# A change to a kernel

A Trainium2 kernel in raw Bass. Each change is traced through the code before it is run; then its result is given, and at the end why.

## The inputs

From the reference program:

~~~python
D_MODEL = 1024
BATCH = 1
SEQ = 1024
DEPTH = 2
HEAD_DIM = 64
N_GROUPS = 4
MIX_W = N_GROUPS * HEAD_DIM
N_BRANCH = 4
CONV_W = 3
Q_LORA = 256
KV_LORA = 128
QK_NOPE = 64
QK_ROPE = 32
QK_HEAD = QK_NOPE + QK_ROPE
V_HEAD = 64
Q_BLOCK = 128
SG_CHUNK = 128
RET_CHUNK = 128
D_FF = 2816
N_EXPERTS = 8
TOP_K = 2
D_FF_EXPERT = 3584
N_DENSE = (DEPTH + 1) // 2
N_MOE = DEPTH // 2
ROPE_THETA = 10000.0
EPS = 1e-6
IN_SIZES = (MIX_W, MIX_W, MIX_W, Q_LORA, KV_LORA, QK_ROPE, MIX_W, MIX_W, MIX_W, MIX_W, MIX_W, MIX_W, N_BRANCH * D_MODEL)
D_IN = 9 * MIX_W + Q_LORA + KV_LORA + QK_ROPE + N_BRANCH * D_MODEL
kernel_name = 'hybrid_gated_mixers_moe_trunk'
~~~

The reference program's inputs, by name, type and shape:

~~~text
x: float32 [1, 1024, 1024]
c: float32 [1, 1024]
positions: int32 [1, 1024]
norm1_g: float32 [2, 1024]
norm2_g: float32 [2, 1024]
ada_w: float32 [2, 1024, 6144]
ada_b: float32 [2, 6144]
w_in: float32 [2, 1024, 6816]
conv_w: float32 [2, 3, 256]
cq_g: float32 [2, 256]
w_uq: float32 [2, 256, 384]
ckv_g: float32 [2, 128]
w_ukv: float32 [2, 128, 512]
qn_g: float32 [2, 96]
kn_g: float32 [2, 96]
gv_g: float32 [2, 4, 64]
w_s: float32 [2, 4, 128, 128]
b_s: float32 [2, 4, 128]
ret_g: float32 [2, 4, 64]
w_branch: float32 [2, 4, 256, 1024]
w_o: float32 [2, 1024, 1024]
ffn_w1: float32 [1, 1024, 2816]
ffn_w3: float32 [1, 1024, 2816]
ffn_w2: float32 [1, 2816, 1024]
router_w: float32 [1, 1024, 8]
router_b: float32 [1, 8]
moe_w1: float32 [1, 8, 1024, 3584]
moe_w3: float32 [1, 8, 1024, 3584]
moe_w2: float32 [1, 8, 3584, 1024]
~~~

## The kernel

This version passes the check below. Parts that the changes do not touch are left out, as marked.

~~~python
from collections import namedtuple
from contextlib import ExitStack, contextmanager
import numpy as np
import concourse.bass as bass
from concourse import mybir
F32 = mybir.dt.float32
F32R = mybir.dt.float32r
I32 = mybir.dt.int32
U32 = mybir.dt.uint32
ACT = mybir.ActivationFunctionType
ALU = mybir.AluOpType
AX = mybir.AxisListType
ds = bass.ds
P = 128
D = 1024
S = 1024
DEPTH = 2
KT = D // P
HALF = 512
NHALF = S // HALF
ST = S // P
HD = 64
NG = 4
MIX = NG * HD
NBR = 4
QL = 256
QKN = 64
QKR = 32
QK = QKN + QKR
FF = 2816
FT = FF // P
NE = 8
# ... lines 33 to 35 left out
TWO_PI = 2.0 * np.pi
C_B, C_C, C_X, C_CQ, C_CKV, C_KR = 0, 256, 512, 768, 1024, 1152
C_SU, C_SV, C_RQ, C_RK, C_RV, C_RG, C_GATE = 1184, 1440, 1696, 1952, 2208, 2464, 2720
(K_ID, K_ONE, K_BLK, K_PRET, K_PMLA, K_NEG, K_TRI, K_LOW) = [P * i for i in range(8)]
# ... lines 40 to 42 left out
K_CD = K_QDEC + 2 * P
K_FRET = K_CD + 2
K_FMLA = K_FRET + 1
K_ITEM = K_FMLA + 1
K_EXP = K_ITEM + 1
K_EPS = K_EXP + NE
K_N = K_EPS + 1
def constants():
# ... lines 51 to 75 left out
    def freq(half):
        return (f(10000.0) ** (-np.arange(half, dtype=f) / f(half))).astype(f)
    c[:, K_FRET] = np.tile(freq(HD // 2), P // (HD // 2))
    c[:, K_FMLA] = np.tile(freq(QKR // 2), P // (QKR // 2))
    c[:, K_ITEM] = i
# ... lines 81 to 86 stand in the diff
@contextmanager
def phase(nc, *names):
    with ExitStack() as stack:
# ... lines 90 to 94 left out
def looped(eng, n, body):
    if n > 1:
        with eng.Fori(0, n - 1) as i:
            body(i, False)
    body(n - 1, True)
def two_pi_parts():
# ... lines 101 to 108 left out
class Memory:
    def __init__(self, nc, stack):
# ... lines 111 to 113 left out
        self.at = {}
        ps = stack.enter_context(nc.psum_tensor("banks", [P, 8, HALF], F32))
        self.ps = ps
        KB = 1024
        o = 0
        self.const = self.place("const", [P, K_N], F32, o)
        o += 9 * KB
        self.small = self.place("small", [P, S_END], F32, o)
        o += KB + KB // 2
        R = o
        self.R = R
# ... lines 125 to 131 left out
        self.table = self.place("rope_tables", [P, 4, S], F32, R + 88 * KB)
# ... lines 133 to 136 left out
        self.w_uq = self.place("w_uq_sb", [P, QL // P, NG * QK], F32, LP)
        self.w_ukv = self.place("w_ukv_sb", [P, NG * (QKN + HD)], F32, LP + 3 * KB)
        self.bs = self.place("bs_sb", [P, 2, P], F32, LP + 5 * KB)
# ... lines 140 to 145 stand in the diff
S_ADA = 0
S_A = S_ADA + DEPTH * 6 * KT
S_COND = S_A + DEPTH * 2 * KT
S_VEC = S_COND + KT
(V_BIAS, V_NORM, V_CW, V_CQ, V_CKV, V_QN, V_KN, V_GV, V_RET, V_N) = (0, 48, 64, 70, 72, 73, 74, 75, 77, 79)
S_END = S_VEC + DEPTH * V_N
def pack_vectors(inp):
    def cols(v):
# ... lines 154 to 161 left out
    return np.ascontiguousarray(np.concatenate(parts, axis=1))
# ... lines 163 to 166 left out
def w_load(sp, s, m, j, b, src, kt=KT):
    sp.wait_ge(s.lo_ready, j + 1)
    sp.dma_start(m.w_raw[b][:, 0:kt, :], src).then_inc((s.raw0, s.raw1)[b], 16)
def w_round(act, s, m, j, r, b, kt=KT):
    act.wait_ge((s.raw0, s.raw1)[b], 16 * r + 16)
    act.wait_ge(s.mm_done, j + 1)
    act.activation(m.w_hi[b][:, 0:kt, :], m.w_raw[b][:, 0:kt, :], ACT.Copy).then_inc(s.hi_ready, 1)
def w_rest(pool, s, m, j, b, kt=KT):
    pool.wait_ge(s.hi_ready, j + 1)
    pool.tensor_tensor(m.w_lo[b][:, 0:kt, :], m.w_raw[b][:, 0:kt, :], m.w_hi[b][:, 0:kt, :].bitcast(F32),
                       ALU.subtract).then_inc(s.lo_ready, 1)
# ... lines 178 to 181 left out
def h_block(pe, m, b, bank, split=None):
    for half in range(NHALF):
        tok = slice(half * HALF, (half + 1) * HALF)
        for k in range(KT):
            if split is not None and half == 0:
                pe.wait_ge(split, k + 1)
            last = mm3(pe, m.ps[:, bank + half, :], m.w_hi[b][:, k, :], m.w_lo[b][:, k, :],
                       m.h_hi[:, k, tok], m.h_lo[:, k, tok], k == 0, k == KT - 1)
# ... lines 190 to 270 stand in the diff
                for k in range(1, KT):
# ... lines 272 to 311 stand in the diff
    with phase(nc, "p_in", "ws_in", "turned", "masked") as (block, s):
        @block.sync
        def _(sp):
# ... lines 315 to 323 left out
        def _(pe):
            pe.wait_ge(s.ws_in, 16)
            for g in range(NG):
                last = pe.transpose(m.ps[:, 0, P * g:P * g + P], ws[:, g, :], cst[:, K_ID:K_ID + P])
            last.then_inc(s.turned, 1)
        @block.vector
        def _(dve):
            dve.wait_ge(s.turned, 1)
            for g in range(NG):
                dve.tensor_tensor(m.ws_t[:, g, :], m.ps[:, 0, P * g:P * g + P], cst[:, K_TRI:K_TRI + P], ALU.mult).then_inc(s.masked, 1)
def norm_phase(nc, m, l, split):
    cst = m.const
    sq = [m.place(f"n_sq{l}{b}", [P, S], F32, m.Z0 + 4096 * b) for b in range(2)]
    rstd = m.place(f"n_rstd{l}", [P, 2, HALF], F32, m.Z0 + 8192)
# ... lines 338 to 340 left out
    with phase(nc, "squared", "summed", "root", "inv", "scaled", "hi", "lo") as (block, s):
# ... lines 342 to 362 left out
        def _(dve):
# ... lines 364 to 370 left out
            for k in range(KT):
# ... lines 372 to 375 left out
                dve.scalar_tensor_tensor(out=tmp[k % 3][:, :], in0=m.x[:, k, :], scalar=m.small[:, A + k:A + k + 1],
                                         in1=rstd[:, :, :].rearrange("p a b -> p (a b)"), op0=ALU.mult, op1=ALU.mult
                                         ).then_inc(s.scaled, 1)
                if split and k:
                    rest(k - 1)
            if split:
# ... lines 382 to 458 stand in the diff
                    dve.wait_ge(s.lo, k - 2)
                dve.scalar_tensor_tensor(out=tmp[k % 3][:, :], in0=m.x[:, k, :], scalar=m.small[:, A + k:A + k + 1],
                                         in1=rstd[:, :, :].rearrange("p a b -> p (a b)"), op0=ALU.mult, op1=ALU.mult
                                         ).then_inc(s.scaled, 1)
# ... lines 463 to 474 stand in the diff
    with phase(nc, "raw0", "raw1", "hi_ready", "lo_ready", "mm_done", "copied") as (block, s):
        @block.sync
        def _(sp):
            with sp.Fori(0, n2) as i:
                for b in range(2):
                    w_load(sp, s, m, 2 * i + b, b, w_view(w, col + P * (2 * i + b)))
        @block.scalar
        def _(act):
            with act.Fori(0, n2) as i:
                for b in range(2):
                    w_round(act, s, m, 2 * i + b, i, b)
        @block.gpsimd
        def _(pool):
            credit_pool(pool, s)
            with pool.Fori(0, n2) as i:
                for b in range(2):
                    w_rest(pool, s, m, 2 * i + b, b)
# ... lines 492 to 516 left out
def conv_lora_phase(nc, m, l):
    cst = m.const
    sq = m.place(f"l_sq{l}", [P, 3, S], F32, m.W0)
    rstd = m.place(f"l_rstd{l}", [P, HALF], F32, m.W0 + 12288)
    with phase(nc, "u", "acc", "y0", "squared", "summed", "root", "inv", "spread", "done") as (block, s):
        @block.scalar
        def _(act):
            act.activation(sq[:, :, :].rearrange("p t n -> p (t n)"), zt(m, 6, 3), ACT.Square).then_inc(s.squared, 1)
            act.wait_ge(s.summed, 1)
            for q, n in ((0, QL), (1, P)):
                r = slice(2 * GR * q, 2 * GR * (q + 1))
                act.activation(rstd[r, :], m.ps[r, 0, :], ACT.Sqrt, bias=cst[r, K_EPS:K_EPS + 1], scale=1.0 / n).then_inc(s.root, 1)
# ... lines 529 to 542 left out
        def _(pool):
            for t in range(2):
                pool.tensor_tensor(zt(m, 2 + t), zt(m, 2 + t), zt(m, 4 + t), ALU.mult).then_inc(s.u, 1)
            for t in range(2):
                pool.wait_ge(s.acc, 3 * t + 3)
                pool.tensor_tensor(m.ys[:, t, :], zt(m, 4 + t), zt(m, t), ALU.mult).then_inc(s.y0, 1)
# ... lines 549 to 567 left out
def qk_phase(nc, m, l):
    cst = m.const
    qk = [m.place(f"qk{l}{n}", [P, 2, S], F32, m.Z0 + 8192 * n if n < 3 else m.W0) for n in range(NG)]
    sq = [m.place(f"qk_sq{l}", [P, 2, S], F32, m.W0 + 8192), m.place(f"qk_sq_b{l}", [P, 2, S], F32, m.Z0 + 8192 * 5)]
    rstd = m.place(f"qk_rstd{l}", [P, HALF], F32, m.W0 + 16384)
    sined = m.ys[:, 4:6, :]
    R = slice(QKN, QK)
# ... lines 575 to 666 left out
    cst = m.const
    v1 = m.place(f"v_ones{l}", [P, ST, NG, P], F32, m.YS4)
    inv = [m.place(f"attn_inv{l}{b}", [P, P], F32, m.Z0 + 4096 * 10 + 512 * b) for b in range(2)]
# ... lines 670 to 672 left out
    steps = [(n, i) for n in range(NG) for i in range(ST)]
    N = len(steps)
    wv = m.w_ukv[:, :].rearrange("p (h c) -> p h c", h=NG)[:, :, QKN:QKN + HD]
    scale = float(QK) ** -0.5
# ... lines 677 to 780 left out
    cst = m.const
    vt = m.place(f"sg_vt{l}", [P, ST, MIX], F32, m.W0)
    sq = m.place(f"sg_sq{l}", [P, 2 * S], F32, m.W0 + 8192)
    rstd = m.place(f"sg_rstd{l}", [P, 2 * S], F32, m.W0 + 16384)
    sine = m.ys[:, 6:8, :]
# ... lines 786 to 826 left out
        def _(pool):
            for t in range(4):
                pool.wait_ge(s.rot_turned, t + 1)
                pool.tensor_tensor(zt(m, 4 + t), zt(m, 4 + t), m.table[:, 0, :], ALU.mult).then_inc(s.cosed, 1)
# ... lines 831 to 856 left out
def retention_phases(nc, m, l):
    cst = m.const
    KB = 1024
# ... lines 860 to 865 left out
    sq = m.place(f"rt_sq{l}", [P, 2 * S], F32, m.Z0 + 16 * KB)
    rstd = m.place(f"rt_rstd{l}", [P, 2 * S], F32, m.Z0 + 24 * KB)
    with phase(nc, "qd", "k_turned", "v_turned", "kd_in", "v_in", "kv", "state", "scored", "decayed", "o", "o_in") as (block, s):
        @block.tensor
        def _(pe):
# ... lines 871 to 879 left out
            for c in range(ST - 1):
# ... lines 881 to 884 left out
                for h in range(NG):
                    rows = slice(HD * (h % 2), HD * (h % 2) + HD)
                    cols = slice(HD * h, HD * h + HD)
# ... lines 888 to 953 left out
    with phase(nc, "mean", "centred", "squared", "summed", "root", "inv", "scaled", "done") as (block, s):
# ... lines 955 to 964 left out
        def _(act):
            act.wait_ge(s.centred, 1)
            act.activation(sq[:, :], out[:, :], ACT.Square).then_inc(s.squared, 1)
            act.wait_ge(s.summed, 1)
            act.activation(rstd[:, :], m.ps[:, 4:8, :].rearrange("p a n -> p (a n)"), ACT.Sqrt, bias=cst[:, K_EPS:K_EPS + 1],
                           scale=1.0 / HD).then_inc(s.root, 1)
        @block.vector
        def _(dve):
# ... lines 973 to 978 left out
            for t in range(2):
# ... lines 980 to 983 left out
                dve.tensor_tensor(m.ys[:, 6 + t, :], sq[:, S * t:S * t + S], zt(m, 10 + t), ALU.mult).then_inc(s.done, 1)
def gate_phase(nc, m, a, l):
    KB = 1024
    merged = m.place(f"merged{l}", [P, KT, S], F32, m.Z0)
# ... lines 988 to 994 stand in the diff
                for n in range(NBR):
# ... lines 996 to 1001 stand in the diff
            def step(mt, last):
                for n in range(NBR):
                    if not (last and n == NBR - 1):
                        w_round(act, s, m, NBR * mt + n + 1, 2 * mt + (n + 1) // 2, (n + 1) % 2)
# ... lines 1006 to 1011 left out
        def _(pool):
            credit_pool(pool, s)
            with pool.Fori(0, KT) as mt:
                for n in range(NBR):
                    w_rest(pool, s, m, NBR * mt + n, n % 2)
        @block.tensor
        def _(pe):
            credit_pe(pe, s)
            with pe.Fori(0, KT) as mt:
                for n in range(NBR):
# ... lines 1022 to 1026 left out
                    for half in range(NHALF):
                        for k in range(2):
                            last = pe.matmul(m.ps[:, 4 * b + 2 + half, :], wb[b][:, k, :],
                                             m.ys[:, 2 * n + k, half * HALF:(half + 1) * HALF], start=(k == 0), stop=(k == 1))
                    last.then_inc(s.mm_done, 1)
# ... lines 1032 to 1037 stand in the diff
                    b = n % 2
                    dve.wait_ge(s.sig_ready, NBR * mt + n + 1)
                    prod = m.ps[:, 4 * b + 2:4 * b + 4, :].rearrange("p a n -> p (a n)")
                    if n == 0:
                        dve.tensor_tensor(dst, sig[b][:, :], prod, ALU.mult).then_inc(s.summed, 1)
                    else:
                        dve.tensor_tensor(sig[b][:, :], sig[b][:, :], prod, ALU.mult).then_inc(s.gated, 1)
# ... lines 1045 to 1055 stand in the diff
                sp.wait_ge(s.added, k + 3)
                sp.dma_start(a.xs[P * k:P * k + P, :], m.x[:, k, :]).then_inc(s.stored, 16)
            for b in range(2):
                w_load(sp, s, m, b, b, w_view(w, P * b))
# ... lines 1060 to 1076 left out
        def _(pool):
            credit_pool(pool, s)
            for b in range(2):
                w_rest(pool, s, m, b, b)
            for j in range(2, KT):
                w_rest(pool, s, m, j, j % 2)
# ... lines 1083 to 1088 stand in the diff
                h_block(pe, m, j % 2, 2 * (j % 2), s.m_lo if j == 0 else None).then_inc(s.mm_done, 1)
        @block.vector
        def _(dve):
            dve.sem_inc(s.added, 2)
# ... lines 1093 to 1098 stand in the diff
                dve.scalar_tensor_tensor(out=m.x[:, j, :], in0=m.ps[:, 2 * (j % 2):2 * (j % 2) + 2, :].rearrange("p a n -> p (a n)"),
                                         scalar=m.small[:, G1 + j:G1 + j + 1], in1=m.x[:, j, :], op0=ALU.mult,
                                         op1=ALU.add).then_inc(s.added, 1)
def ffn_phases(nc, m, a, l):
    KB = 1024
    hid_hi = m.place(f"hid_hi{l}", [P, FT, HALF], F32R, m.R + 88 * KB)
    hid_lo = m.place(f"hid_lo{l}", [P, FT, HALF], F32R, m.R + 132 * KB)
# ... lines 1106 to 1122 stand in the diff
                    w_round(act, s, m, b, 0, b)
                def step(i, last):
                    for c in range(2):
# ... lines 1126 to 1134 left out
            def _(pool):
                credit_pool(pool, s)
                with pool.Fori(0, FT) as f:
                    for b in range(2):
# ... lines 1139 to 1145 stand in the diff
                        for b in range(2):
                            pe.wait_ge(s.lo_ready, 4 * i + 2 * c + b + 3)
                            for k in range(KT):
# ... lines 1149 to 1156 stand in the diff
                        f = 2 * i + c
                        dve.wait_ge(s.silu, f + 1)
                        dve.wait_ge(s.mm_done, 2 * f + 4)
                        dve.tensor_tensor(hid_f[c][:, :], act_t[c][:, :], m.ps[:, 2 * c + 1, :], ALU.mult).then_inc(s.hid, 1)
                        dve.wait_ge(s.hid, f + 3)
                        dve.tensor_scalar(hid_hi[:, ds(f, 1), :], hid_f[c][:, :].rearrange("p (o n) -> p o n", o=1), 1.0, None,
                                          ALU.mult).then_inc(s.hid_hi, 1)
# ... lines 1164 to 1169 stand in the diff
                for j in range(KT):
                    c = j % 2
                    if j >= 2:
# ... lines 1173 to 1184 left out
            def _(act):
                for j in range(KT):
                    c = j % 2
                    for q, (k0, k1) in enumerate(parts):
                        w_round(act, s, m, 3 * j + q, (3 * j + q) // 2, (c + q) % 2, k1 - k0)
            @block.gpsimd
            def _(pool):
                credit_pool(pool, s)
                with pool.Fori(0, KT // 2) as i:
                    for c in range(2):
                        for q, (k0, k1) in enumerate(parts):
                            w_rest(pool, s, m, 6 * i + 3 * c + q, (c + q) % 2, k1 - k0)
# ... lines 1197 to 1218 left out
ITEM = 256
# ... lines 1220 to 1224 left out
def moe_memory(m):
    KB = 1024
    R = m.R
# ... lines 1228 to 1233 left out
def route_phase(nc, m, a, l):
    cst = m.const
# ... lines 1236 to 1245 left out
    mx, sm, inv, tw = (m.place(n, [P, ST], F32, big + 2560 + 32 * i) for i, n in enumerate(("r_mx", "r_sm", "r_inv", "r_tw")))
    cnt, off, nch, end, beg, c0, c1, hot, val = (m.place(n, [P, NE], F32, big + 2688 + 32 * i) for i, n in enumerate(
# ... lines 1248 to 1286 left out
        def _(act):
            for t in range(ST):
                act.wait_ge(s.turned, t + 1)
                act.activation(m.hrow[:, t, :], m.ps[:, 2 * (t % 2):2 * (t % 2) + 2, :].rearrange("p a n -> p (a n)"), ACT.Copy).then_inc(s.h_in, 1)
            act.wait_ge(s.shifted, 1)
            act.activation(pr[:, :, :], lg[:, :, :], ACT.Exp).then_inc(s.exped, 1)
# ... lines 1293 to 1295 left out
            def chain(ins):
                nonlocal n
                n += 1
                ins.then_inc(s.step, 1)
                dve.wait_ge(s.step, n)
# ... lines 1301 to 1358 left out
        def _(dve):
            dve.memset(zero[:, :, :], 0.0).then_inc(s.zeroed, 1)
        @block.sync
        def _(sp):
            sp.wait_ge(s.zeroed, 1)
            sp.dma_start(a.rows[SLOTS:SLOTS + ITEM, :].rearrange("(t p) n -> p t n", p=P), zero[:, :, :]).then_inc(s.filled, 16)
            sp.wait_ge(s.filled, 16)
        @block.gpsimd
        def _(pool):
            for t in range(ST):
                for q in range(2):
                    pool.indirect_dma_start(a.rows, bass.IndirectOffsetOnAxis(ap=m.slot[:, t, q:q + 1].bitcast(U32), axis=0),
                                            m.hrow[:, t, :], None).then_inc(s.scattered, 16)
            pool.wait_ge(s.scattered, 16 * 2 * ST)
def expert_phase(nc, m, a, l):
    KB = 1024
    R = m.R
    e2 = l // 2
    hid_hi = m.place("e_hid_hi", [P, 2 * NF2, ITEM], F32R, R)
    hid_lo = m.place("e_hid_lo", [P, 2 * NF2, ITEM], F32R, R + 28 * KB)
# ... lines 1379 to 1682 left out
def combine_phase(nc, m, a, l):
    KB = 1024
    cst = m.const
    R = m.R
    xt = m.place("c_xt", [P, KT, S], F32, R)
# ... lines 1688 to 1713 left out
        def _(act):
            for t in range(ST):
                b = t % 2
                act.wait_ge((s.ga0, s.ga1)[b], 16 * (t // 2) + 16)
                act.activation(ya[b][:, :], ya[b][:, :], ACT.Copy, scale=m.top_w[:, t, 0:1]).then_inc(s.scaled, 1)
# ... lines 1719 to 1781 left out
def kernel(**inputs):
# ... lines 1783 to 1786 left out
    for name in _INS:
        v = np.ascontiguousarray(inputs[name])
        arrays[f"in_{name}_dram"] = v
        args[name] = nc.dram_tensor(f"in_{name}_dram", v.shape, mybir.dt.from_np(v.dtype), kind="ExternalInput").ap()
    arrays["in_vectors_dram"] = pack_vectors({k: np.asarray(v) for k, v in inputs.items()})
    args["vectors"] = nc.dram_tensor("in_vectors_dram", (P, KT + DEPTH * V_N), F32, kind="ExternalInput").ap()
    arrays["in_const_dram"] = constants()
    args["const"] = nc.dram_tensor("in_const_dram", (P, K_N), F32, kind="ExternalInput").ap()
    args["out"] = nc.dram_tensor("out_0_dram", (1, S, D), F32, kind="ExternalOutput").ap()
    args["xs"] = nc.dram_tensor("x_scratch", (D, S), F32, kind="Internal").ap()
# ... lines 1797 to 1799 left out
    args["tables"] = nc.dram_tensor("table_scratch", (P, 4, S), F32, kind="Internal").ap()
# ... lines 1801 to 1803 left out
~~~

## The check

Each version is built for the chip and then run in the instruction-level simulator with its race detector on. The run must end, and the outputs must be finite and agree with the reference within bounds. A version can fail by a data race, a semaphore race, a deadlock, NaN or inf, wrong values, a read of memory that it has not written, or a refusal by the build. The simulator fills memory that was never written with NaN and refuses most reads of bytes that still belong to an earlier tile.

## Change 1, to the kernel above

~~~diff
--- before.py
+++ after.py
@@ -81,6 +81,7 @@
     c[:, K_EXP:K_EXP + NE] = np.arange(NE)
     c[:, K_EPS] = EPS
     return c
+ADA0 = 16
 SEM0 = 104
 SW_DMA = ("scattered", "ga0", "ga1", "gb0", "gb1")
 SEM_SW = 160
@@ -140,6 +141,8 @@
         self.ws_t = self.place("ws_t", [P, NG, P], F32, LP + 6 * KB)
         self.Z0 = R + 146 * KB
         self.z = self.place("z", [P, 12, 2, HALF], F32, self.Z0)
+        self.rstd0 = self.place("norm_rstd", [P, 2, HALF], F32, self.Z0 + 32 * KB)
+        self.ada_part = self.place("ada_parts", [P, 48 * P - ADA0 * P], F32, R + 88 * KB)
         self.top = R + 194 * KB
     def place(self, name, shape, dt, offset):
         return self.nc.alloc_sbuf_tensor_at(name, shape, dt, offset=self.base + offset)
@@ -190,81 +193,88 @@
     return last
 def w_view(w2d, col, n=P):
     return w2d.rearrange("(k p) n -> p k n", p=P)[:, :, ds(col, n)]
+def ada_bias(dve, m, l, first, n, sums):
+    v = S_VEC + V_N * l + V_BIAS + first
+    o = S_ADA + 48 * l + first
+    return dve.tensor_tensor(m.small[:, o:o + n], sums, m.small[:, v:v + n], ALU.add)
+def ada_scale(dve, m, l, q):
+    sc = S_ADA + 48 * l + 8 * (3 * q + 1)
+    i = S_A + 8 * (2 * l + q)
+    g = S_VEC + V_N * l + V_NORM + 8 * q
+    return dve.scalar_tensor_tensor(out=m.small[:, i:i + 8], in0=m.small[:, sc:sc + 8], scalar=1.0, in1=m.small[:, g:g + 8],
+                                    op0=ALU.add, op1=ALU.mult)
+def cond_wide(m, n):
+    return m.small[:, S_COND:S_COND + KT].rearrange("p (k o) -> p k o", o=1).broadcast_to([P, KT, n])
 def opening_phase(nc, m, a):
     KB = 1024
     cst = m.const
-    GRP = 6
-    W = P * GRP
-    NB = 6 * D // W
+    W = HALF
+    NB = ADA0 * P // W
     xrow = m.place("x_rows", [P, ST, D], F32, m.R)
-    xt = m.place("x_turned", [P, 2, 2, HALF], F32, m.R + 32 * KB)
-    pos_i = m.place("pos_i", [P, S], I32, m.R + 48 * KB)
-    pos_f, ang, cnt, red, wrap = (m.place(n, [P, S], F32, m.R + (52 + 4 * i) * KB)
-                                  for i, n in enumerate(("pos_f", "ang", "cnt", "red", "wrap")))
-    part_sum = [m.place(f"ada_part{b}", [P, W], F32, m.R + (72 + 3 * b) * KB) for b in range(2)]
-    wb = [m.place(f"ada_w{b}", [P, KT, W], F32, m.R + (104 + 24 * b) * KB) for b in range(3)]
-    two_pi = two_pi_parts()
-    edge = 3.1415925
-    with phase(nc, "c_in", "p_in", "x_in", "w0", "w1", "w2", "turned", "copied", "stored0", "stored1", "saved", "step", "reduced",
-               "used", "silu", "scaled", "added", "summed", "folded") as (block, s):
-        w_in = (s.w0, s.w1, s.w2)
+    sq = [m.place(f"o_sq{b}", [P, HALF], F32, m.R + (32 + 2 * b) * KB) for b in range(2)]
+    part_sum = [m.place(f"ada_part{b}", [P, W], F32, m.R + (36 + 2 * b) * KB) for b in range(2)]
+    wb = [m.place(f"ada_w{j}", [P, KT, W], F32, m.R + o * KB) for j, o in enumerate((136, 152, 88, 40))]
+    rstd = m.rstd0
+    with phase(nc, "c_in", "id_in", "x_in0", "x_in1", "w0", "w1", "w2", "w3", "turned", "copied", "squared", "totals", "root", "inv",
+               "silu", "scaled", "added", "summed", "folded") as (block, s):
+        w_in = (s.w0, s.w1, s.w2, s.w3)
+        x_in = (s.x_in0, s.x_in1)
+        steps = [(half, k) for half in range(NHALF) for k in range(KT)]
         @block.sync
         def _(sp):
+            sp.dma_start(cst[:, :], a.const).then_inc(s.id_in, 16)
+            for half in range(NHALF):
+                sp.dma_start(xrow[:, 4 * half:4 * half + 4, :],
+                             a.x.rearrange("o (t p) d -> p (o t) d", p=P)[:, 4 * half:4 * half + 4, :]).then_inc(x_in[half], 16)
             sp.dma_start(m.small[:, S_COND:S_END], a.vectors).then_inc(s.c_in, 16)
-            sp.dma_start(pos_i[:, :], a.positions.rearrange("o s -> (o s)").partition_broadcast(P)).then_inc(s.p_in, 16)
-            sp.dma_start(cst[:, :], a.const).then_inc(s.c_in, 16)
-            sp.dma_start(xrow[:, :, :], a.x.rearrange("o (t p) d -> p (o t) d", p=P)).then_inc(s.x_in, 16)
-            for j in range(DEPTH * NB):
-                if j >= 3:
-                    sp.wait_ge(s.added, j - 2)
-                sp.dma_start(wb[j % 3][:, :, :], w_view(a.ada_w[j // NB], (j % NB) * W, W)).then_inc(w_in[j % 3], 16)
+            for j in range(NB):
+                sp.dma_start(wb[j][:, :, :], w_view(a.ada_w[0], j * W, W)).then_inc(w_in[j], 16)
         @block.tensor
         def _(pe):
-            pe.wait_ge(s.c_in, 32)
-            pe.wait_ge(s.x_in, 16)
-            for k in range(KT):
-                if k >= 2:
-                    pe.wait_ge(s.copied, k - 1)
-                for t in range(ST):
-                    last = pe.transpose(m.ps[:, 2 * (k % 2) + t // 4, P * (t % 4):P * (t % 4 + 1)],
-                                        xrow[:, t, P * k:P * (k + 1)], cst[:, K_ID:K_ID + P])
+            def total(n):
+                half, k = steps[n]
+                pe.wait_ge(s.squared, n + 1)
+                pe.matmul(m.ps[:, 6 + half, :], cst[:, K_ONE:K_ONE + P], sq[n % 2][:, :],
+                          start=(k == 0), stop=(k == KT - 1)).then_inc(s.totals, 1)
+            pe.wait_ge(s.id_in, 16)
+            for n, (half, k) in enumerate(steps):
+                if k == 0:
+                    pe.wait_ge(x_in[half], 16)
+                if n >= 4:
+                    pe.wait_ge(s.copied, n - 3)
+                    pe.wait_ge(s.squared, n - 3)
+                for t in range(4):
+                    last = pe.transpose(m.ps[:, n % 4, P * t:P * (t + 1)], xrow[:, 4 * half + t, P * k:P * (k + 1)],
+                                        cst[:, K_ID:K_ID + P])
                 last.then_inc(s.turned, 1)
-            for j in range(DEPTH * NB):
+                if n:
+                    total(n - 1)
+            total(len(steps) - 1)
+            for j in range(NB):
                 pe.wait_ge(s.added, j + 1)
-                for i in range(GRP):
-                    last = pe.matmul(m.ps[:, 7, j * GRP + i:j * GRP + i + 1], part_sum[j % 2][:, P * i:P * i + P],
+                for i in range(W // P):
+                    c = j * (W // P) + i
+                    last = pe.matmul(m.ps[:, 5, c:c + 1], part_sum[j % 2][:, P * i:P * i + P],
                                      cst[:, K_ONE:K_ONE + 1], start=True, stop=True)
                 last.then_inc(s.summed, 1)
+        @block.scalar
+        def _(act):
+            act.wait_ge(s.c_in, 16)
+            act.activation(m.small[:, S_COND:S_COND + KT], m.small[:, S_COND:S_COND + KT], ACT.Silu).then_inc(s.silu, 1)
+            for n, (half, k) in enumerate(steps):
+                act.wait_ge(s.turned, n + 1)
+                act.activation(m.x[:, k, half * HALF:(half + 1) * HALF], m.ps[:, n % 4, :], ACT.Copy).then_inc(s.copied, 1)
+                if n >= 2:
+                    act.wait_ge(s.totals, n - 1)
+                act.activation(sq[n % 2][:, :], m.ps[:, n % 4, :], ACT.Square).then_inc(s.squared, 1)
+            act.wait_ge(s.totals, len(steps))
+            act.activation(rstd[:, :, :], m.ps[:, 6:8, :], ACT.Sqrt, bias=cst[:, K_EPS:K_EPS + 1], scale=1.0 / D).then_inc(s.root, 1)
         @block.vector
         def _(dve):
-            n = 0
-            def chain(ins):
-                nonlocal n
-                n += 1
-                ins.then_inc(s.step, 1)
-                dve.wait_ge(s.step, n)
-            dve.wait_ge(s.p_in, 16)
-            dve.wait_ge(s.c_in, 32)
-            chain(dve.tensor_copy(pos_f[:, :], pos_i[:, :]))
-            for t, col in enumerate((K_FRET, K_FMLA)):
-                if t:
-                    dve.wait_ge(s.used, 2)
-                chain(dve.tensor_scalar(ang[:, :], pos_f[:, :], cst[:, col:col + 1], None, ALU.mult))
-                chain(dve.tensor_scalar(cnt[:, :], ang[:, :], float(np.float32(1.0 / TWO_PI)), None, ALU.mult))
-                chain(dve.tensor_scalar(cnt[:, :], cnt[:, :], 12582912.0, None, ALU.add))
-                chain(dve.tensor_scalar(cnt[:, :], cnt[:, :], -12582912.0, None, ALU.add))
-                for part in two_pi:
-                    chain(dve.scalar_tensor_tensor(out=ang[:, :], in0=cnt[:, :], scalar=-part, in1=ang[:, :],
-                                                   op0=ALU.mult, op1=ALU.add))
-                dve.tensor_scalar(red[:, :], ang[:, :], edge, -edge, ALU.min, ALU.max).then_inc(s.reduced, 1)
-                chain(dve.tensor_scalar(ang[:, :], ang[:, :], float(np.pi / 2), None, ALU.add))
-                chain(dve.tensor_scalar(wrap[:, :], ang[:, :], edge, -float(TWO_PI), ALU.is_gt, ALU.mult))
-                chain(dve.tensor_tensor(ang[:, :], ang[:, :], wrap[:, :], ALU.add))
-                dve.tensor_scalar(wrap[:, :], ang[:, :], edge, -edge, ALU.min, ALU.max).then_inc(s.reduced, 1)
             dve.wait_ge(s.silu, 1)
-            for j in range(DEPTH * NB):
-                w, acc = wb[j % 3], part_sum[j % 2][:, :]
-                dve.wait_ge(w_in[j % 3], 16 * (j // 3) + 16)
+            for j in range(NB):
+                w, acc = wb[j], part_sum[j % 2][:, :]
+                dve.wait_ge(w_in[j], 16)
                 if j >= 2:
                     dve.wait_ge(s.summed, j - 1)
                 dve.tensor_scalar(acc, w[:, 0, :], m.small[:, S_COND:S_COND + 1], None, ALU.mult).then_inc(s.scaled, 1)
@@ -272,40 +282,13 @@
                     dve.wait_ge(s.scaled, (KT - 1) * j + k)
                     dve.scalar_tensor_tensor(out=acc, in0=w[:, k, :], scalar=m.small[:, S_COND + k:S_COND + k + 1], in1=acc,
                                              op0=ALU.mult, op1=ALU.add).then_inc(s.scaled if k < KT - 1 else s.added, 1)
-            dve.wait_ge(s.summed, DEPTH * NB)
-            for l in range(DEPTH):
-                v = S_VEC + V_N * l + V_BIAS
-                dve.tensor_tensor(m.small[:, S_ADA + 48 * l:S_ADA + 48 * l + 48], m.ps[:, 7, 48 * l:48 * l + 48],
-                                  m.small[:, v:v + 48], ALU.add).then_inc(s.folded, 1)
-            dve.wait_ge(s.folded, DEPTH)
-            for l in range(DEPTH):
-                for q in range(2):
-                    sc = S_ADA + 48 * l + 8 * (3 * q + 1)
-                    i = 8 * (2 * l + q)
-                    g = S_VEC + V_N * l + V_NORM + 8 * q
-                    dve.scalar_tensor_tensor(out=m.small[:, S_A + i:S_A + i + 8], in0=m.small[:, sc:sc + 8], scalar=1.0,
-                                             in1=m.small[:, g:g + 8], op0=ALU.add, op1=ALU.mult).then_inc(s.folded, 1)
-        @block.scalar
-        def _(act):
-            act.wait_ge(s.c_in, 32)
-            act.activation(m.small[:, S_COND:S_COND + KT], m.small[:, S_COND:S_COND + KT], ACT.Silu).then_inc(s.silu, 1)
-            for t in range(2):
-                act.wait_ge(s.reduced, 2 * t + 1)
-                act.activation(m.table[:, 2 * t + 1, :], red[:, :], ACT.Sin).then_inc(s.used, 1)
-                act.wait_ge(s.reduced, 2 * t + 2)
-                act.activation(m.table[:, 2 * t, :], wrap[:, :], ACT.Sin).then_inc(s.used, 1)
-            act.wait_ge(s.used, 4)
-            act.dma_start(a.tables, m.table[:, :, :]).then_inc(s.saved, 16)
-            for k in range(KT):
-                act.wait_ge(s.turned, k + 1)
-                if k >= 2:
-                    act.wait_ge((s.stored0, s.stored1)[k % 2], 16 * (k // 2))
-                act.activation(xt[:, k % 2], m.ps[:, 2 * (k % 2):2 * (k % 2) + 2, :], ACT.Copy).then_inc(s.copied, 1)
-                act.wait_ge(s.copied, k + 1)
-                act.dma_start(a.xs[P * k:P * (k + 1), :], xt[:, k % 2]).then_inc((s.stored0, s.stored1)[k % 2], 16)
-            act.wait_ge(s.saved, 16)
-            act.wait_ge(s.stored0, 16 * KT // 2)
-            act.wait_ge(s.stored1, 16 * KT // 2)
+                if j == NB - 2:
+                    dve.wait_ge(s.root, 1)
+                    dve.reciprocal(rstd[:, :, :], rstd[:, :, :]).then_inc(s.inv, 1)
+            dve.wait_ge(s.summed, NB)
+            ada_bias(dve, m, 0, 0, ADA0, m.ps[:, 5, 0:ADA0]).then_inc(s.folded, 1)
+            dve.wait_ge(s.folded, 1)
+            ada_scale(dve, m, 0, 0).then_inc(s.folded, 1)
 def param_phase(nc, m, a, l):
     ws = m.place(f"ws_nat{l}", [P, NG, P], F32, m.W0)
     cst = m.const
@@ -382,77 +365,132 @@
                 rest(KT - 1)
 def norm_project_phase(nc, m, a, l, col, nblocks, tail_col):
     cst = m.const
-    T = m.Z0 + 24 * 1024
+    KB = 1024
+    T = m.Z0 + 24 * KB
+    first = l == 0
     sq = [m.place(f"np_sq{l}{b}", [P, S], F32, T + 4096 * b) for b in range(2)]
-    rstd = m.place(f"np_rstd{l}", [P, 2, HALF], F32, T + 8192)
+    rstd = m.rstd0
     tmp = [m.place(f"np_tmp{l}{b}", [P, S], F32, T + 12288 + 4096 * b) for b in range(3)]
+    if first:
+        pos_i = m.place("pos_i", [P, S], I32, m.R + 104 * KB)
+        pos_f, ang, cnt, red, wrap = (m.place(n, [P, S], F32, m.R + (108 + 4 * i) * KB)
+                                      for i, n in enumerate(("pos_f", "ang", "cnt", "red", "wrap")))
+    two_pi = two_pi_parts()
+    edge = 3.1415925
     A = S_A + 16 * l
     B = S_ADA + 48 * l
     w = a.w_in[l]
-    n2 = nblocks // 2
+    cols = [col + P * j for j in range(nblocks - 1)] + [tail_col]
     with phase(nc, "x0", "x1", "x2", "x3", "squared", "summed", "root", "inv", "scaled", "hi", "lo",
-               "raw0", "raw1", "hi_ready", "lo_ready", "mm_done", "copied") as (block, s):
+               "raw0", "raw1", "hi_ready", "lo_ready", "mm_done", "copied",
+               "stored", "p_in", "chained", "reduced", "used", "saved") as (block, s):
         x_in = (s.x0, s.x1, s.x2, s.x3)
         @block.sync
         def _(sp):
-            for k in range(KT):
-                if k >= 4:
-                    sp.wait_ge(x_in[k % 4], 16)
-                sp.dma_start(m.x[:, k, :], a.xs[P * k:P * k + P, :]).then_inc(x_in[k % 4], 16)
-            def step(i, last):
-                for b in range(2):
-                    c = tail_col if last and b else col + P * (2 * i + b)
-                    w_load(sp, s, m, 2 * i + b, b, w_view(w, c))
-            looped(sp, n2, step)
+            if not first:
+                for k in range(KT):
+                    if k >= 4:
+                        sp.wait_ge(x_in[k % 4], 16)
+                    sp.dma_start(m.x[:, k, :], a.xs[P * k:P * k + P, :]).then_inc(x_in[k % 4], 16)
+            for j in range(2):
+                w_load(sp, s, m, j, j, w_view(w, cols[j]))
+            if first:
+                for k in range(KT):
+                    sp.dma_start(a.xs[P * k:P * (k + 1), :], m.x[:, k, :]).then_inc(s.stored, 16)
+                sp.wait_ge(s.stored, 16 * KT)
+                sp.wait_ge(s.lo, KT)
+                sp.dma_start(pos_i[:, :], a.positions.rearrange("o s -> (o s)").partition_broadcast(P)).then_inc(s.p_in, 16)
+            for j in range(2, nblocks):
+                w_load(sp, s, m, j, j % 2, w_view(w, cols[j]))
         @block.scalar
         def _(act):
-            for k in range(KT):
-                act.wait_ge(x_in[k % 4], 16 * (k // 4) + 16)
-                if k >= 2:
-                    act.wait_ge(s.summed, k - 1)
-                act.activation(sq[k % 2][:, :], m.x[:, k, :], ACT.Square).then_inc(s.squared, 1)
+            def sine(t):
+                act.wait_ge(s.reduced, 2 * t + 1)
+                act.activation(m.table[:, 2 * t + 1, :], red[:, :], ACT.Sin).then_inc(s.used, 1)
+                act.wait_ge(s.reduced, 2 * t + 2)
+                act.activation(m.table[:, 2 * t, :], wrap[:, :], ACT.Sin).then_inc(s.used, 1)
+            if not first:
+                for k in range(KT):
+                    act.wait_ge(x_in[k % 4], 16 * (k // 4) + 16)
+                    if k >= 2:
+                        act.wait_ge(s.summed, k - 1)
+                    act.activation(sq[k % 2][:, :], m.x[:, k, :], ACT.Square).then_inc(s.squared, 1)
             for b in range(2):
                 w_round(act, s, m, b, 0, b)
-            act.wait_ge(s.summed, KT)
-            act.activation(rstd[:, :, :], m.ps[:, 0:2, :], ACT.Sqrt, bias=cst[:, K_EPS:K_EPS + 1], scale=1.0 / D).then_inc(s.root, 1)
+            if not first:
+                act.wait_ge(s.summed, KT)
+                act.activation(rstd[:, :, :], m.ps[:, 0:2, :], ACT.Sqrt, bias=cst[:, K_EPS:K_EPS + 1], scale=1.0 / D).then_inc(s.root, 1)
             for k in range(KT):
                 act.wait_ge(s.scaled, k + 1)
                 act.activation(m.h_hi[:, k, :], tmp[k % 3][:, :], ACT.Identity, bias=m.small[:, B + k:B + k + 1]).then_inc(s.hi, 1)
-            with act.Fori(1, n2) as i:
-                for b in range(2):
-                    w_round(act, s, m, 2 * i + b, i, b)
+            for j in range(2, nblocks):
+                w_round(act, s, m, j, j // 2, j % 2)
+                if first and j == 4:
+                    sine(0)
+                if first and j == 8:
+                    sine(1)
+            if first:
+                act.wait_ge(s.used, 4)
+                act.dma_start(a.tables, m.table[:, :, :]).then_inc(s.saved, 16)
+                act.wait_ge(s.saved, 16)
         @block.gpsimd
         def _(pool):
             credit_pool(pool, s)
-            with pool.Fori(0, n2) as i:
-                for b in range(2):
-                    w_rest(pool, s, m, 2 * i + b, b)
+            for j in range(nblocks):
+                w_rest(pool, s, m, j, j % 2)
         @block.tensor
         def _(pe):
             credit_pe(pe, s)
-            for k in range(KT):
-                pe.wait_ge(s.squared, k + 1)
-                for half in range(NHALF):
-                    last = pe.matmul(m.ps[:, half, :], cst[:, K_ONE:K_ONE + P], sq[k % 2][:, half * HALF:(half + 1) * HALF],
-                                     start=(k == 0), stop=(k == KT - 1))
-                last.then_inc(s.summed, 1)
-            for b in range(2):
-                pe.wait_ge(s.lo_ready, b + 3)
-                h_block(pe, m, b, 2 * b, s.lo if b == 0 else None).then_inc(s.mm_done, 1)
-            with pe.Fori(1, n2) as i:
-                for b in range(2):
-                    pe.wait_ge(s.lo_ready, 2 * i + b + 3)
-                    pe.wait_ge(s.copied, 2 * i + b - 1)
-                    h_block(pe, m, b, 2 * b).then_inc(s.mm_done, 1)
+            if not first:
+                for k in range(KT):
+                    pe.wait_ge(s.squared, k + 1)
+                    for half in range(NHALF):
+                        last = pe.matmul(m.ps[:, half, :], cst[:, K_ONE:K_ONE + P], sq[k % 2][:, half * HALF:(half + 1) * HALF],
+                                         start=(k == 0), stop=(k == KT - 1))
+                    last.then_inc(s.summed, 1)
+            for j in range(nblocks):
+                pe.wait_ge(s.lo_ready, j + 3)
+                if j >= 2:
+                    pe.wait_ge(s.copied, j - 1)
+                h_block(pe, m, j % 2, 2 * (j % 2), s.lo if j == 0 else None).then_inc(s.mm_done, 1)
         @block.vector
         def _(dve):
             def rest(k):
                 dve.wait_ge(s.hi, k + 1)
                 dve.scalar_tensor_tensor(out=m.h_lo[:, k, :], in0=tmp[k % 3][:, :], scalar=m.small[:, B + k:B + k + 1],
                                          in1=m.h_hi[:, k, :].bitcast(F32), op0=ALU.add, op1=ALU.subtract).then_inc(s.lo, 1)
-            dve.wait_ge(s.root, 1)
-            dve.reciprocal(rstd[:, :, :], rstd[:, :, :]).then_inc(s.inv, 1)
-            dve.wait_ge(s.inv, 1)
+            n = 0
+            def chain(ins):
+                nonlocal n
+                n += 1
+                ins.then_inc(s.chained, 1)
+                dve.wait_ge(s.chained, n)
+            def angle(t):
+                if t == 0:
+                    dve.wait_ge(s.p_in, 16)
+                    dve.wait_ge(s.stored, 16 * KT)
+                    chain(dve.tensor_copy(pos_f[:, :], pos_i[:, :]))
+                else:
+                    dve.wait_ge(s.used, 2)
+                col = K_FMLA if t else K_FRET
+                chain(dve.tensor_scalar(ang[:, :], pos_f[:, :], cst[:, col:col + 1], None, ALU.mult))
+                chain(dve.tensor_scalar(cnt[:, :], ang[:, :], float(np.float32(1.0 / TWO_PI)), None, ALU.mult))
+                chain(dve.tensor_scalar(cnt[:, :], cnt[:, :], 12582912.0, None, ALU.add))
+                chain(dve.tensor_scalar(cnt[:, :], cnt[:, :], -12582912.0, None, ALU.add))
+            def fold(t):
+                for part in two_pi:
+                    chain(dve.scalar_tensor_tensor(out=ang[:, :], in0=cnt[:, :], scalar=-part, in1=ang[:, :],
+                                                   op0=ALU.mult, op1=ALU.add))
+            def edges(t):
+                dve.tensor_scalar(red[:, :], ang[:, :], edge, -edge, ALU.min, ALU.max).then_inc(s.reduced, 1)
+                chain(dve.tensor_scalar(ang[:, :], ang[:, :], float(np.pi / 2), None, ALU.add))
+                chain(dve.tensor_scalar(wrap[:, :], ang[:, :], edge, -float(TWO_PI), ALU.is_gt, ALU.mult))
+                chain(dve.tensor_tensor(ang[:, :], ang[:, :], wrap[:, :], ALU.add))
+                dve.tensor_scalar(wrap[:, :], ang[:, :], edge, -edge, ALU.min, ALU.max).then_inc(s.reduced, 1)
+            if not first:
+                dve.wait_ge(s.root, 1)
+                dve.reciprocal(rstd[:, :, :], rstd[:, :, :]).then_inc(s.inv, 1)
+                dve.wait_ge(s.inv, 1)
             for k in range(KT):
                 if k >= 3:
                     dve.wait_ge(s.hi, k - 2)
@@ -463,12 +501,17 @@
                 if k:
                     rest(k - 1)
             rest(KT - 1)
-            with dve.Fori(0, n2) as i:
-                for b in range(2):
-                    dve.wait_ge(s.mm_done, 2 * i + b + 3)
-                    dve.tensor_scalar(m.z[:, ds(2 * i + b, 1), :, :],
-                                      m.ps[:, 2 * b:2 * b + 2, :].rearrange("p (o a) n -> p o a n", o=1),
-                                      1.0, None, ALU.mult).then_inc(s.copied, 1)
+            for j in range(nblocks):
+                dve.wait_ge(s.mm_done, j + 3)
+                dve.tensor_scalar(m.z[:, j:j + 1, :, :],
+                                  m.ps[:, 2 * (j % 2):2 * (j % 2) + 2, :].rearrange("p (o a) n -> p o a n", o=1),
+                                  1.0, None, ALU.mult).then_inc(s.copied, 1)
+                if first and j in (1, 5):
+                    angle(j // 4)
+                if first and j in (2, 6):
+                    fold(j // 4)
+                if first and j in (3, 7):
+                    edges(j // 4)
 def project_phase(nc, m, a, l, col, nblocks):
     w = a.w_in[l]
     n2 = nblocks // 2
@@ -988,7 +1031,12 @@
     wb = [m.place(f"w_br{l}{b}", [P, 2, P], F32, m.Z0 + (32 + b) * KB) for b in range(2)]
     sig = [m.place(f"sig{l}{b}", [P, S], F32, m.Z0 + (34 + 4 * b) * KB) for b in range(2)]
     w = a.w_in[l]
-    with phase(nc, "raw0", "raw1", "br0", "br1", "hi_ready", "lo_ready", "mm_done", "sig_ready", "gated", "summed") as (block, s):
+    ada = l == 0
+    if ada:
+        ada_raw = [m.place(f"g_ada_raw{b}", [P, KT, P], F32, m.R + (136 + 4 * b) * KB) for b in range(2)]
+        ada_prod = m.place("g_ada_prod", [P, KT, P], F32, m.Z0 + 42 * KB)
+    with phase(nc, "raw0", "raw1", "br0", "br1", "hi_ready", "lo_ready", "mm_done", "sig_ready", "gated", "summed",
+               "ada0", "ada1", "ada_mult", "ada_sum") as (block, s):
         @block.sync
         def _(sp):
             with sp.Fori(0, KT) as mt:
@@ -996,6 +1044,10 @@
                     sp.wait_ge(s.mm_done, NBR * mt + n + 1)
                     w_load(sp, s, m, NBR * mt + n, n % 2, w_view(w, P * mt + (C_GATE + D * n)))
                     sp.dma_start(wb[n % 2][:, :, :], w_view(a.w_branch[l, n], P * mt)).then_inc((s.br0, s.br1)[n % 2], 16)
+                    if ada:
+                        sp.wait_ge(s.ada_mult, NBR * mt + n + 1)
+                        sp.dma_start(ada_raw[n % 2][:, :, :], w_view(a.ada_w[0], P * (NBR * mt) + P * (n + ADA0))
+                                     ).then_inc((s.ada0, s.ada1)[n % 2], 16)
         @block.scalar
         def _(act):
             w_round(act, s, m, 0, 0, 0)
@@ -1032,6 +1084,9 @@
         @block.vector
         def _(dve):
             dve.sem_inc(s.summed, 2)
+            if ada:
+                dve.sem_inc(s.ada_mult, 2)
+                dve.sem_inc(s.ada_sum, 1)
             with dve.Fori(0, KT) as mt:
                 dst = merged[:, ds(mt, 1), :].rearrange("p o n -> p (o n)")
                 for n in range(NBR):
@@ -1045,11 +1100,18 @@
                         dve.wait_ge(s.gated, (NBR - 1) * mt + n)
                         dve.wait_ge(s.summed, NBR * mt + n + 2)
                         dve.tensor_tensor(dst, dst, sig[b][:, :], ALU.add).then_inc(s.summed, 1)
+                    if ada:
+                        dve.wait_ge((s.ada0, s.ada1)[b], 32 * mt + 16 * (n // 2) + 16)
+                        dve.wait_ge(s.ada_sum, NBR * mt + n + 1)
+                        dve.tensor_tensor(ada_prod[:, :, :], ada_raw[b][:, :, :], cond_wide(m, P), ALU.mult).then_inc(s.ada_mult, 1)
+                        dve.wait_ge(s.ada_mult, NBR * mt + n + 3)
+                        dve.tensor_reduce(m.ada_part[:, ds(P * (NBR * mt + n), P)], ada_prod[:, :, :].rearrange("p k n -> p n k"),
+                                          AX.X, ALU.add).then_inc(s.ada_sum, 1)
     return merged
 def out_proj_phase(nc, m, a, l, merged):
     w = a.w_o[l]
     G1 = S_ADA + 48 * l + 16
-    with phase(nc, "raw0", "raw1", "hi_ready", "lo_ready", "mm_done", "m_hi", "m_lo", "x_in", "added", "stored") as (block, s):
+    with phase(nc, "raw0", "raw1", "hi_ready", "lo_ready", "mm_done", "m_hi", "m_lo", "x_in", "added", "stored", "ada_sums", "folded") as (block, s):
         @block.sync
         def _(sp):
             def store(k):
@@ -1083,6 +1145,10 @@
         @block.tensor
         def _(pe):
             credit_pe(pe, s)
+            if l == 0:
+                for i in range(48 - ADA0):
+                    last = pe.matmul(m.ps[:, 7, i:i + 1], m.ada_part[:, P * i:P * i + P], m.const[:, K_ONE:K_ONE + 1], start=True, stop=True)
+                last.then_inc(s.ada_sums, 1)
             for j in range(KT):
                 pe.wait_ge(s.lo_ready, j + 3)
                 pe.wait_ge(s.added, j + 1)
@@ -1093,6 +1159,12 @@
             for k in range(KT):
                 dve.wait_ge(s.m_hi, k + 1)
                 dve.tensor_tensor(m.h_lo[:, k, :], merged[:, k, :], m.h_hi[:, k, :].bitcast(F32), ALU.subtract).then_inc(s.m_lo, 1)
+            if l == 0:
+                dve.wait_ge(s.ada_sums, 1)
+                ada_bias(dve, m, 0, ADA0, 48 - ADA0, m.ps[:, 7, 0:48 - ADA0]).then_inc(s.folded, 1)
+                dve.wait_ge(s.folded, 1)
+                ada_scale(dve, m, 0, 1).then_inc(s.folded, 1)
+                dve.wait_ge(s.folded, 2)
             dve.wait_ge(s.x_in, 16)
             for j in range(KT):
                 dve.wait_ge(s.mm_done, j + 3)
@@ -1106,17 +1178,30 @@
     act_t = [m.place(f"f_act{l}{b}", [P, HALF], F32, m.R + (176 + 2 * b) * KB) for b in range(2)]
     hid_f = [m.place(f"f_hid{l}{b}", [P, HALF], F32, m.R + (180 + 2 * b) * KB) for b in range(2)]
     x_t = [m.place(f"f_x{l}{b}", [P, HALF], F32, m.R + (184 + 2 * b) * KB) for b in range(2)]
+    AW = 2 * P
+    ada_raw = m.place("f_ada_raw", [P, KT, AW], F32, m.R + 188 * KB)
+    ada_sum = m.place("f_ada_sum", [P, AW], F32, m.R + 196 * KB)
     G2 = S_ADA + 48 * l + 40
     e = l // 2
     parts = [(0, 8), (8, 16), (16, FT)]
     for half in range(NHALF):
         tok = slice(half * HALF, (half + 1) * HALF)
-        with phase(nc, "raw0", "raw1", "hi_ready", "lo_ready", "mm_done", "silu", "hid", "hid_hi", "hid_lo") as (block, s):
+        with phase(nc, "raw0", "raw1", "hi_ready", "lo_ready", "mm_done", "silu", "hid", "hid_hi", "hid_lo",
+                   "ada", "ada_mult", "ada_sum", "ada_out", "folded") as (block, s):
             @block.sync
             def _(sp):
+                def ada_load(j):
+                    sp.wait_ge(s.ada_sum, j + 1)
+                    sp.dma_start(ada_raw[:, :, :], w_view(a.ada_w[l + 1], AW * j, AW)).then_inc(s.ada, 16)
                 with sp.Fori(0, FT) as f:
                     for b, w in enumerate((a.ffn_w1[e], a.ffn_w3[e])):
                         w_load(sp, s, m, 2 * f + b, b, w_view(w, P * f))
+                    if half == 0:
+                        ada_load(f)
+                if half == 1:
+                    for j in (0, 1):
+                        sp.wait_ge(s.ada_sum, j + 1)
+                        sp.dma_start(ada_raw[:, :, :], w_view(a.ada_w[l + 1], AW * (FT + j), AW)).then_inc(s.ada, 16)
             @block.scalar
             def _(act):
                 for b in range(2):
@@ -1139,7 +1224,14 @@
                         w_rest(pool, s, m, 2 * f + b, b)
             @block.tensor
             def _(pe):
+                def ada_total(j, at):
+                    pe.wait_ge(s.ada_sum, j + 2)
+                    for i in range(2):
+                        last = pe.matmul(m.ps[:, 7, ds(2 * at + i, 1)], ada_sum[:, P * i:P * i + P], m.const[:, K_ONE:K_ONE + 1],
+                                         start=True, stop=True)
+                    last.then_inc(s.ada_out, 1)
                 credit_pe(pe, s)
+                pe.sem_inc(s.ada_out, 1)
                 with pe.Fori(0, FT // 2) as i:
                     for c in range(2):
                         pe.wait_ge(s.hid, 2 * i + c + 1)
@@ -1149,8 +1241,20 @@
                                 last = mm3(pe, m.ps[:, 2 * c + b, :], m.w_hi[b][:, k, :], m.w_lo[b][:, k, :],
                                            m.h_hi[:, k, tok], m.h_lo[:, k, tok], k == 0, k == KT - 1)
                             last.then_inc(s.mm_done, 1)
+                        if half == 0:
+                            ada_total(2 * i + c, 2 * i + c)
+                if half == 1:
+                    for j in (0, 1):
+                        ada_total(j, FT + j)
             @block.vector
             def _(dve):
+                def ada_part(j):
+                    dve.wait_ge(s.ada, 16 * j + 16)
+                    dve.tensor_tensor(ada_raw[:, :, :], ada_raw[:, :, :], cond_wide(m, AW), ALU.mult).then_inc(s.ada_mult, 1)
+                    dve.wait_ge(s.ada_mult, j + 1)
+                    dve.wait_ge(s.ada_out, j + 1)
+                    dve.tensor_reduce(ada_sum[:, :], ada_raw[:, :, :].rearrange("p k n -> p n k"), AX.X, ALU.add).then_inc(s.ada_sum, 1)
+                dve.sem_inc(s.ada_sum, 1)
                 dve.sem_inc(s.hid, 2)
                 with dve.Fori(0, FT // 2) as i:
                     for c in range(2):
@@ -1164,6 +1268,16 @@
                         dve.wait_ge(s.hid_hi, f + 1)
                         dve.tensor_tensor(hid_lo[:, ds(f, 1), :], hid_f[c][:, :].rearrange("p (o n) -> p o n", o=1),
                                           hid_hi[:, ds(f, 1), :].bitcast(F32), ALU.subtract).then_inc(s.hid_lo, 1)
+                        if half == 0:
+                            ada_part(f)
+                if half == 1:
+                    for j in (0, 1):
+                        ada_part(j)
+                    dve.wait_ge(s.ada_out, 3)
+                    ada_bias(dve, m, l + 1, 0, 48, m.ps[:, 7, 0:48]).then_inc(s.folded, 1)
+                    dve.wait_ge(s.folded, 1)
+                    for q in range(2):
+                        ada_scale(dve, m, l + 1, q).then_inc(s.folded, 1)
         with phase(nc, "raw0", "raw1", "hi_ready", "lo_ready", "mm_done", "x0", "x1", "tile", "added", "st0", "st1") as (block, s):
             @block.sync
             def _(sp):
~~~

### Trace

1. Hunks in order.
- `ADA0 = 16`.
- `Memory`: `rstd0` at Z0+32 KB (R+178..182), `ada_part` [P, 4096] at R+88..104 KB.
- Helpers `ada_bias`, `ada_scale`, `cond_wide`.
- `opening_phase`: transposes into banks n%4, ACT writes `m.x` and `sq`, totals in banks 6 and 7, ada sums in bank 5, four `wb` buffers, rope tables removed.
- `norm_project_phase`: layer 0 skips load and squares, stores `xs`, builds the rope tables; loops unrolled; new semaphores `stored`, `p_in`, `chained`, `reduced`, `used`, `saved`.
- `gate_phase`: `ada_raw`, `ada_prod`, writes `ada_part`.
- `out_proj_phase`: bank 7 columns 0..31, folds.
- `ffn_phases`: `f_ada_raw` R+188, `f_ada_sum` R+196, bank 7 columns 0..47.

2. Opening layout, KB from R: `xrow` 0..32, `sq` 32..36, `part_sum` 36..40, `wb` (16 KB each) at 136, 152, 88, 40, `rstd0` 178..182. These are disjoint. The offset of `m.x` (32 KB) is left out, so an overlap with a `wb` cannot be tested. NB = 16·128/512 = 4, and `w_in[j]` is waited at 16 once each.

3. Opening banks. Step n=4 reuses bank 0 after `copied ≥ 1` and `squared ≥ 1`, both readers of step 0. `sq[n % 2]` at n=2 waits `totals ≥ 1`, the matmul of step 0; at n=15 it waits 14, step 13. `total(n-1)` follows the transposes of step n, and ACT's wait at step n needs only `total(n-2)`, so no cycle forms. Sqrt waits `totals ≥ 16`. PE then writes bank 5, which DVE reads after `summed ≥ 4`. The accumulations sit in banks 6 and 7 apart from the transposes. The Sqrt bias `cst` is ordered by `id_in` → PE → `turned`.

4. Opening DVE. The reciprocal waits `root ≥ 1`; `rstd0` is next read in a later phase. `ada_bias` fills S_ADA 0..15; `ada_scale(0,0)` reads 8..15 after `folded ≥ 1`. `norm_project_phase` reads B = 0..7 and A = S_A 0..7, both written.

5. `norm_project_phase`, T = Z0+24 KB: `sq` 24..32, `rstd0` 32..36 equals the old T+8192, `tmp` 36..48. z blocks 8 to 11 cover them, written after the norm loop on DVE, behind `mm_done`, which is behind `lo ≥ 8`. Does the removed `root`/`inv` chain matter for layer 0? PE's first write to bank 0 has no earlier reader in the phase, so nothing is lost.

6. Rope scratch occupies R+104..128 and `table` R+88..104; `m.x` may lie beneath, its offset unprinted. `pos_i` is loaded after `stored ≥ 128` and `lo ≥ 8`. `lo` reaches 8 at `rest(7)`, which waits `hi ≥ 8`, which follows `scaled ≥ 8`, the last read of `m.x`. `angle(0)` waits `p_in` and `stored`. Every later scratch or table write follows from these, so an overlap with `m.x` would be ordered. The eight stores share `stored`, waited only at the full 128.

7. Deadlock there? SP issues blocks 0 and 1, then waits `lo ≥ 8`, which needs only ACT's two `w_round` calls and the norm loop. `sine(0)` follows `w_round(4)` and needs `edges(0)` after the copy of j=3, which needs `mm_done ≥ 6`, reachable from `w_round(3)`. `angle(1)` at j=5 waits `used ≥ 2`, given before `w_round(5)`. `sine(1)` after `w_round(8)` needs j=7. This requires nblocks ≥ 9 for `used ≥ 4`; the call is left out. No cycle appears.

8. Neighbours in `edges`. The first instruction reads `ang` into `red` and increments `reduced`; the next writes `ang` with no wait between. Is that a race? Both are DVE, a write after a read. The Trainium skill, "PSUM — Partial Sum Buffer", states that the VectorE queue is strict FIFO; its page "VectorE: DVE Perf Modes" warns about read-after-write, and each such pair here passes through `chain`; neither says how the race detector judges a write after a read, so this stays open. The last `wrap` write follows `chain(ang + wrap)`. For t=1 the last `ang` read of `edges(0)` is covered by `used ≥ 2`, since the second Sin waits `reduced ≥ 2`. That wait also frees `red` and `wrap`.

9. Gate. `ada_mult` starts at 2. Load q waits `ada_mult ≥ q+1`: q=2 needs 3, the multiply of q=0, same buffer. DVE waits `32·mt + 16·(n//2) + 16`: mt=1, n=3 gives 64, the fourth load on `ada1`. The multiply waits `ada_sum ≥ q+1`, reduce q−1 done with credit 1; the reduce waits `q+3`. Columns run from 128·16 to 128·47+128 = 6144. `ada_part` ends at 32·128 = 4096. `sig` ends at Z0+42, `ada_prod` 42..46. `ada_raw` R+136..144: the offset of LP and the placement of `ys` are left out. SP's wait for multiply q−2 precedes `w_load(q+1)`, and that multiply waits for `sig_ready` of q−2, its own earlier load and reduce q−3, so it releases.

10. `out_proj`. `ada_part` is read at the start by PE. Does the `x_in` load into `m.x` overwrite it unordered? That needs `m.x` within R+88..104; the offset and the load are both unprinted, so this stays open. Bank 7 is read after `ada_sums ≥ 1`, `h_block` uses banks 0..3. G1 = 16..23 is written before `folded ≥ 2`, ahead of its use.

11. FFN space. `top = R + 194 KB`, yet `f_ada_raw` spans 188..196 and `f_ada_sum` 196..197. In bytes: R = 9216 + 1536 = 10752; the end is 10752 + 201728 = 212480. The Trainium skill, "SBUF — State Buffer", gives 224 KiB active less 16 KiB scratch, 212992 bytes. With `base` at the first usable byte a few hundred bytes remain. `base` and the use of `top` are left out.

12. FFN counts, half 0. Credits: `ada_sum` 1, `ada_out` 1. Load j waits `ada_sum ≥ j+1`, reduce j−1 done. Reduce j waits `ada_mult ≥ j+1` and `ada_out ≥ j+1`, total j−1. `ada_total(j)` waits `j+2`. Load j+1 cannot be issued before multiply j, so `ada ≥ 16j+16` is met by one load only. PE stalls at `ada_total(f)` until DVE finishes f, which needs `mm_done ≥ 2f+4` and `silu`; ACT's prefetch of blocks 2f+2, 2f+3 needs SP past `ada_load(f)`, which needs only reduce f−1. That resolves. j=21 writes columns 42, 43.

13. Half 1 writes columns 44..47; `ada_out ≥ 3` covers both. Columns 0..43 must survive: `start=True` clears bits, not data, and the banks of the down phase are left out. The matmul output `ds(2 * at + i, 1)` with a register offset is new; fp32 keeps it aligned, and the Trainium skill does not say whether it is refused. Loads reach 256·24 = 6144. `ada_w[l + 1]` is valid for dense layer 0. The reduce inputs are strided SBUF views on DVE, partitions in dim 0.

14. No printed line gives a certain fault. The possible ones rank: an unseen overlap of `ada_raw`, `ada_part` or `wb` with live data; space beyond `top`, a few hundred bytes from the limit; the register-offset matmul. The riskiest new access that can be traced is the `pos_i` load near `m.x`, closed by `sp.wait_ge(s.stored, 16 * KT)` and `sp.wait_ge(s.lo, KT)`. The forecast is a pass.

Verdict before the run: it passes the check (chance of passing: 62 in 100).

### Result

The version passed the check. It also gave the right result on a Trainium2 chip.

## Why change 1 passed

A near version read memory that it had not written, or went out of bounds:

~~~text
RuntimeError: Attempt to read data for sbuf tensor np_rstd0_459 (id: 39) accessed memory that's potentially conflicting with
  - o_rstd_78 (line 148, 
~~~

From that version to this one:

~~~diff
--- before.py
+++ after.py
@@ -142,5 +142,5 @@
         self.Z0 = R + 146 * KB
         self.z = self.place("z", [P, 12, 2, HALF], F32, self.Z0)
-        self.RSTD0 = self.Z0 + 32 * KB
+        self.rstd0 = self.place("norm_rstd", [P, 2, HALF], F32, self.Z0 + 32 * KB)
         self.ada_part = self.place("ada_parts", [P, 48 * P - ADA0 * P], F32, R + 88 * KB)
         self.top = R + 194 * KB
@@ -215,5 +215,5 @@
     part_sum = [m.place(f"ada_part{b}", [P, W], F32, m.R + (36 + 2 * b) * KB) for b in range(2)]
     wb = [m.place(f"ada_w{j}", [P, KT, W], F32, m.R + o * KB) for j, o in enumerate((136, 152, 88, 40))]
-    rstd = m.place("o_rstd", [P, 2, HALF], F32, m.RSTD0)
+    rstd = m.rstd0
     with phase(nc, "c_in", "id_in", "x_in0", "x_in1", "w0", "w1", "w2", "w3", "turned", "copied", "squared", "totals", "root", "inv",
                "silu", "scaled", "added", "summed", "folded") as (block, s):
@@ -370,5 +370,5 @@
     first = l == 0
     sq = [m.place(f"np_sq{l}{b}", [P, S], F32, T + 4096 * b) for b in range(2)]
-    rstd = m.place(f"np_rstd{l}", [P, 2, HALF], F32, m.RSTD0)
+    rstd = m.rstd0
     tmp = [m.place(f"np_tmp{l}{b}", [P, S], F32, T + 12288 + 4096 * b) for b in range(3)]
     if first:
@@ -1087,4 +1087,5 @@
             if ada:
                 dve.sem_inc(s.ada_mult, 2)
+                dve.sem_inc(s.ada_sum, 1)
             with dve.Fori(0, KT) as mt:
                 dst = merged[:, ds(mt, 1), :].rearrange("p o n -> p (o n)")
@@ -1102,4 +1103,5 @@
                     if ada:
                         dve.wait_ge((s.ada0, s.ada1)[b], 32 * mt + 16 * (n // 2) + 16)
+                        dve.wait_ge(s.ada_sum, NBR * mt + n + 1)
                         dve.tensor_tensor(ada_prod[:, :, :], ada_raw[b][:, :, :], cond_wide(m, P), ALU.mult).then_inc(s.ada_mult, 1)
                         dve.wait_ge(s.ada_mult, NBR * mt + n + 3)
~~~

The easiest place to break is the hand-over of the norm scale from `opening_phase` to `norm_project_phase`. With `first` true, the `Sqrt` and `dve.reciprocal` of `norm_project_phase` are skipped, so the first access to `rstd` there is a read, `in1=rstd[:, :, :]`. The only writer is the opening phase.

`self.rstd0 = self.place("norm_rstd", ...)` and the two lines `rstd = m.rstd0` make writer and reader one tensor.

The near version placed two tensors at the same `m.RSTD0`: `o_rstd`, which the opening wrote, and `np_rstd{l}`, which layer 0 read without writing. The message names that pair: a read of `np_rstd0_459` conflicting with `o_rstd_78`.

The rule comes from the check and the message: the simulator refuses most reads of bytes that still belong to an earlier tile. The original kernel's own `np_rstd{l}` was safe because its `Sqrt` wrote under that name before any read.

Both names have the same offset, shape and dtype, so a chip would likely read the right values from the near version on this point; not run. The pass on the chip covers this version only.

The trace in hindsight. The forecast was right. Steps 4 and 5 held the deciding facts: "`rstd0` is next read in a later phase" and the offset Z0+32 KB. They never stated that one shared placed tensor keeps the read legal, and step 14 named the `pos_i` load as the riskiest access instead.

One count in step 5 is off: z blocks are 4 KB each, so blocks 8 to 11 cover `rstd0` and `tmp` at 32..48, while `sq` at 24..32 lies under blocks 6 and 7; those too are written after the norm loop, so the conclusion holds. Recounted from step 11: 10752 + 201728 = 212480, a few hundred bytes below the limit of about 208 KiB.

Steps 2, 6, 7, 9, 10, 11 and 13 rested on left-out lines: the offset of `m.x`, `nblocks`, LP and `ys`, `base` and `top`, and the down-phase banks. The pass settles them for this build: no harmful overlap showed, the space fit, and the matmul output `ds(2 * at + i, 1)` was accepted.

To carry over. When a change moves a producer into an earlier phase and skips it in the later one, check that the later read uses the same placed tensor the producer wrote, not a second name at the same offset.
